# A change to a kernel

A Trainium2 kernel in Tile for eight cores. Each change is traced through the code before it is run; then its result is given, and at the end why.

## The inputs

From the reference program:

~~~python
D_MODEL = 1024
BATCH = 1
SEQ = 256
DEPTH = 2
N_MIXERS = 2
N_HEADS = 16
HEAD_DIM = D_MODEL // N_HEADS
MOBA_BLOCK = 256
MOBA_TOPK = 3
Q_CHUNK = 128
POOL_WINDOWS = (2, 4, 8, 16)
N_POOL_GROUPS = len(POOL_WINDOWS)
POOL_GROUP_DIM = D_MODEL // N_POOL_GROUPS
D_FF = ((8 * D_MODEL // 3 + 127) // 128) * 128
N_ATTN_LAYERS = (DEPTH + N_MIXERS - 1) // N_MIXERS
N_POOL_LAYERS = DEPTH // N_MIXERS
EPS = 1e-6
NEG = -1e30
kernel_name = "hybrid_moba_pool_macaron"
_drawn_inputs = setup_float32
def setup_float32(seed: int = 0) -> dict:
    key = jax.random.key(0)
    ks = jax.random.split(key, 11)
    f32 = jnp.float32
    x = jax.random.normal(ks[0], (BATCH, SEQ, D_MODEL), f32)
    ln_gains = 1.0 + 0.02 * jax.random.normal(ks[1], (DEPTH, 3, D_MODEL), f32)
    ffn_w_gate = jax.random.normal(ks[2], (DEPTH, 2, D_MODEL, D_FF), f32) * D_MODEL ** -0.5
    ffn_w_up = jax.random.normal(ks[3], (DEPTH, 2, D_MODEL, D_FF), f32) * D_MODEL ** -0.5
    ffn_w_down = jax.random.normal(ks[4], (DEPTH, 2, D_FF, D_MODEL), f32) * D_FF ** -0.5
    attn_w_qkv = jax.random.normal(ks[5], (N_ATTN_LAYERS, D_MODEL, 3 * D_MODEL), f32) * D_MODEL ** -0.5
    attn_w_o = jax.random.normal(ks[6], (N_ATTN_LAYERS, D_MODEL, D_MODEL), f32) * D_MODEL ** -0.5
    pool_w = jax.random.normal(ks[7], (N_POOL_LAYERS, N_POOL_GROUPS, POOL_GROUP_DIM, POOL_GROUP_DIM), f32) * POOL_GROUP_DIM ** -0.5
    pool_scale = 1.0 + 0.1 * jax.random.normal(ks[8], (N_POOL_LAYERS, D_MODEL), f32)
    final_gain = 1.0 + 0.02 * jax.random.normal(ks[9], (D_MODEL,), f32)
    return {"x": x, "ln_gains": ln_gains, "ffn_w_gate": ffn_w_gate, "ffn_w_up": ffn_w_up,
            "ffn_w_down": ffn_w_down, "attn_w_qkv": attn_w_qkv, "attn_w_o": attn_w_o,
            "pool_w": pool_w, "pool_scale": pool_scale, "final_gain": final_gain}
def setup_float32(seed=0):
    import zlib
    import numpy as np
    out = dict(_drawn_inputs(seed))
    spreads = {}
    factors = {}
    for name, (base, spread) in spreads.items():
        noise = np.random.default_rng([zlib.crc32(name.encode()), seed]).standard_normal(out[name].shape)
        drawn = base * np.exp(spread * noise) if base else spread * noise
        out[name] = __import__('jax').numpy.asarray(drawn.astype(out[name].dtype))
    for name, factor in factors.items():
        out[name] = (out[name] * factor).astype(out[name].dtype)
    return out
def setup_inputs():
    return {k: jnp.asarray(v).astype(jnp.bfloat16) for k, v in setup_float32(0).items()}
~~~

## The kernel

This version passes the check below.

~~~python
import numpy as np
from concourse import mybir
import concourse.bass as bass
AX = ("core_a", "core_b", "hbm")
D, S, DFF, F = 1024, 256, 2816, 352
EPS = 1e-6
BF = mybir.dt.bfloat16
FP = mybir.dt.float32
ACT = mybir.ActivationFunctionType
ALU = mybir.AluOpType
ENG = mybir.EngineType
def input_shard_spec():
    return {
        "ffn_w_gate": (None, None, None, AX),
        "ffn_w_up": (None, None, None, AX),
        "ffn_w_down": (None, None, AX, None),
        "attn_w_o": (None, None, AX),
        "pool_w": (None, ("core_a", "core_b"), None, "hbm"),
        "pool_scale": (None, AX),
        "final_gain": (AX,),
    }
def _alibi_table():
    q = np.arange(128)[:, None]
    k = np.arange(256)[None, :]
    dist = 128 + q - k
    t = np.zeros((8, 128, 2, 256), np.float32)
    for c in range(8):
        for i in range(2):
            slope = np.float32(2.0 ** (-8.0 * (2 * c + i + 1) / 16))
            t[c, :, i, :] = np.where(dist >= 0, -8 * slope * dist.astype(np.float32), np.float32(-8e30))
    return t
def _pool_table(np_bf):
    t = np.arange(128)[:, None]
    tp = np.arange(128)[None, :]
    out = np.zeros((8, 128, 3, 128), np.float32)
    for c in range(8):
        w = (2, 4, 8, 16)[c // 2]
        d = tp - t
        inwin = (d >= 0) & (d < w)
        out[c, :, 0, :] = np.where(inwin, 1.0 / np.minimum(tp + 1, w), 0.0) - (d == 0)
        out[c, :, 1, :] = np.where(inwin, 1.0 / w, 0.0) - (d == 0)
        d2 = d + 128
        out[c, :, 2, :] = np.where((d2 >= 0) & (d2 < w), 1.0 / w, 0.0)
    return out.astype(np_bf)
def kernel(tc, ins, outs):
    nc = tc.nc
    np_bf = mybir.dt.np(BF) if hasattr(mybir.dt, "np") else None
    if np_bf is None:
        import ml_dtypes
        np_bf = ml_dtypes.bfloat16
    ident_np = np.eye(128, dtype=np.float32)
    t_alibi = nc.inline_tensor(_alibi_table(), name="alibi_tab")
    t_pool = nc.inline_tensor(_pool_table(np_bf), name="pool_tab")
    t_idb = nc.inline_tensor(np.concatenate([ident_np, 0.5 * ident_np], 1).astype(np_bf), name="ident_tab")
    t_idf = nc.inline_tensor(ident_np, name="identf_tab")
    out = outs[0]
    with tc.sbuf_pool(name="sb", bufs=1) as sb, tc.psum_pool(name="ps", bufs=1) as ps:
        cnt = [0]
        ROT = dict(snd=3, s=1, pr=2, dgs=2, ptb=2, o=2, sq=2, xg=4, res=4, resg=4, dg=2, rb=4, gs=2, sl=2, s2=2, a=2,
                   ms=4, vb=2, rc=4, ot=2, sf=2, junk=2, ssrow=4)
        def T(shape, dt, nm):
            cnt[0] += 1
            if nm in ROT:
                return sb.tile(shape, dt, name=f"{nm}_{cnt[0]}", tag=nm, bufs=ROT[nm])
            return sb.tile(shape, dt, name=f"{nm}_{cnt[0]}")
        def P(shape, tag, dt=FP, bufs=1):
            cnt[0] += 1
            return ps.tile(shape, dt, name=f"p{tag}_{cnt[0]}", tag=tag, bufs=bufs)
        idb = T([128, 256], BF, "idb")
        idf = T([128, 128], FP, "idf")
        ident, halfid = idb[:, 0:128], idb[:, 128:256]
        onesf = T([128, 128], FP, "onesf")
        onesb = T([128, 1], BF, "onesb")
        mhalf = T([128, 1], FP, "mhalf")
        ones8 = T([8, 128], BF, "ones8")
        ones1 = T([1, 128], BF, "ones1")
        xt = [T([128, 1024], BF, "xt") for _ in range(2)]
        x0 = [T([128, 8, 128], BF, "x0") for _ in range(2)]
        g0row = T([8, 128], BF, "g0row")
        g0 = T([128, 8], FP, "g0")
        sqj = T([128, 1024], BF, "sqj")
        grow = T([6, 128], BF, "grow")
        prow = T([1, 128], BF, "prow")
        wz = T([128, 512], BF, "wz")
        warm = T([128, 1], FP, "warm")
        gfrow = T([1, 128], BF, "gfrow")
        gcol = T([128, 8], FP, "gcol")
        psg = T([128, 1], FP, "psg")
        pscol = T([128, 1], FP, "pscol")
        gfb = T([128, 128], FP, "gfb")
        alibi = T([128, 2, 256], FP, "alibi")
        pmat = T([128, 3, 128], BF, "pmat")
        wg = [T([128, 8, 384], BF, f"wg{f}") for f in range(4)]
        wu = [T([128, 8, 384], BF, f"wu{f}") for f in range(4)]
        wd = [T([128, 3, 1024], BF, f"wd{f}") for f in range(4)]
        wqkv = T([128, 8, 3, 128], BF, "wqkv")
        wo = T([128, 8, 128], BF, "wo")
        wpool = T([128, 2, 128], BF, "wpool")
        RX = [x0] + [[T([128, 8, 128], BF, f"rx{n}") for _ in range(2)] for n in range(1, 6)]
        RS = [None] + [[T([8, 128], BF, f"rs{n}") for _ in range(2)] for n in range(1, 6)]
        RA = [[T([128, 8, 128], BF, f"ra{n}") for _ in range(2)] for n in range(4)]
        RO = [T([128, 8, 128], BF, "ro") for _ in range(2)]
        RF = [T([128, 8, 65], FP, "rf") for _ in range(2)]
        recvs = [t[:] for g in RX[1:] + RS[1:] + RA for t in g] + [t[:] for t in RO + RF]
        nc.vector.memset(wz[:], 0.0)
        nc.vector.memset(mhalf[:], -0.5)
        dma = nc.sync.dma_start
        dma(out=xt[0][:], in_=ins["x"][0, 0:128, :])
        nc.scalar.dma_start(out=idb[:], in_=t_idb[:, :])
        nc.scalar.dma_start(out=g0row[:], in_=ins["ln_gains"][0, 0].rearrange("(k p) -> k p", k=8))
        nc.scalar.activation(out=warm[:], in_=mhalf[:], func=ACT.Silu)
        def ffn_loads(f):
            l, i = f // 2, f % 2
            g = ins["ffn_w_gate"][l, i].rearrange("(k p) f -> p k f", p=128)
            u = ins["ffn_w_up"][l, i].rearrange("(k p) f -> p k f", p=128)
            r = []
            for w, src in ((wg[f], g), (wu[f], u)):
                for q in range(4):
                    r.append((w[:, 2 * q:2 * q + 2, 0:F], src[:, 2 * q:2 * q + 2, :]))
            for kt in range(3):
                n = 128 if kt < 2 else 96
                r.append((wd[f][0:n, kt, :], ins["ffn_w_down"][l, i, kt * 128:kt * 128 + n, :]))
            return r
        lq = ffn_loads(0)
        for d, src in lq[0:4]:
            dma(out=d, in_=src)
        dma(out=xt[1][:], in_=ins["x"][0, 128:256, :])
        for d, src in lq[4:]:
            dma(out=d, in_=src)
        pid = nc.sync.partition_id()
        dma(out=grow[:], in_=ins["ln_gains"][:, :, bass.ds(pid * 128, 128)].rearrange("l i f -> (l i) f"))
        wq_src = ins["attn_w_qkv"][0].rearrange("(k p) f -> p k f", p=128)
        lq = []
        for j in range(3):
            for q in range(2):
                lq.append((wqkv[:, 4 * q:4 * q + 4, j, :], wq_src[:, 4 * q:4 * q + 4, bass.ds(pid * 128 + j * 1024, 128)]))
        lq.append((alibi[:], t_alibi[bass.ds(pid, 1)].rearrange("o p a b -> (o p) a b")))
        wo_src = ins["attn_w_o"][0].rearrange("(k p) f -> p k f", p=128)
        for q in range(2):
            lq.append((wo[:, 4 * q:4 * q + 4, :], wo_src[:, 4 * q:4 * q + 4, :]))
        lq += ffn_loads(1)
        lq.append((prow[:], ins["pool_scale"][:, :]))
        lq += ffn_loads(2)
        lq.append((wpool[:], ins["pool_w"][0, 0].rearrange("(k p) f -> p k f", p=128)))
        lq.append((pmat[:], t_pool[bass.ds(pid, 1)].rearrange("o p a b -> (o p) a b")))
        lq.append((gfrow[:], ins["final_gain"][:].unsqueeze(0)))
        lq += ffn_loads(3)
        sync_dep = mybir.DependencyInfo(mybir.DependencyClass.Sync, mybir.DependencyReason.DATA)
        last_mm = [None]
        for d, src in lq[:4]:
            dma(out=d, in_=src)
        lq = lq[4:]
        def pump(n=1):
            for _ in range(n):
                if lq:
                    d, src = lq.pop(0)
                    li = dma(out=d, in_=src)
                    if last_mm[0] is not None:
                        tc.add_manual_dep(li.ins, last_mm[0].ins.name, sync_dep, reason="paced load")
        nc.vector.memset(onesb[:], 1.0)
        nc.vector.memset(onesf[:], 1.0)
        nc.vector.memset(ones8[:], 1.0)
        nc.vector.memset(ones1[:], 1.0)
        for f in range(4):
            (nc.vector if f == 0 else nc.gpsimd).memset(wg[f][:, :, F:384], 0.0)
            (nc.vector if f == 0 else nc.gpsimd).memset(wu[f][:, :, F:384], 0.0)
        nc.vector.tensor_copy(out=idf[:], in_=ident)
        pid_pe = nc.tensor.partition_id()
        own = nc.tensor.snap(pid_pe * 128)
        grp2 = nc.tensor.snap((pid_pe // 2) * 2)
        groups = [list(range(8))]
        with tc.collective(replica_groups=groups, shared_outs=recvs, sems=36) as cc, \
                tc.manual_schedule(engines={ENG.PE, ENG.Activation, ENG.DVE, ENG.Pool}):
            sem_i = [0]
            def bcast(dst, src, **kw):
                s = cc.sems[sem_i[0]]
                sem_i[0] += 1
                inc = cc.remote_dma_broadcast_einops(dst, src, remote_sem=s, **kw)
                cc.wait_inc(s, inc, acquire=[dst])
            res = [None, None]
            resg = [None, None]
            rcol = [None, None]
            rbc = [None, None]
            sqt = [None, None]
            def square(h):
                sq = T([128, 128], BF, "sq")
                nc.scalar.activation(out=sq[:], in_=res[h][:], func=ACT.Square, scale=1.0 / 32)
                sqt[h] = sq
            def publish(n, h):
                p = P([1, 128], "m", bufs=2)
                nc.tensor.matmul(p[:], lhsT=onesb[:], rhs=sqt[h][:], start=True, stop=True)
                row = T([1, 128], BF, "ssrow")
                nc.vector.tensor_copy(out=row[:], in_=p[:])
                bcast(RS[n][h][:], row[:], repeat="R p f -> S (R p) f")
            def new_x(n, h, p, col, addg):
                xg = T([128, 128], BF, "xg")
                nc.vector.scalar_tensor_tensor(out=xg[:], in0=p, scalar=col, in1=addg, op0=ALU.mult, op1=ALU.add)
                bcast(RX[n][h][:], xg[:], repeat="R p f -> S p R f")
            def prep_resg(n, h):
                rg = T([128, 128], FP, "resg")
                nc.scalar.activation(out=rg[:], in_=res[h][:], func=ACT.Copy, scale=gcol[:, n:n + 1])
                resg[h] = rg
            def start_ss(h):
                ss = T([128, 1], FP, "ms")
                nc.scalar.activation(out=sqj[:], in_=xt[h][:], func=ACT.Square, scale=1.0 / 32, accum_out=ss[:])
                to_rstd(h, ss[:])
            def start_t(h):
                ps = []
                for q, tag in enumerate(("d2", "s", "m", "m")):
                    p = P([128, 2, 128], tag, dt=BF, bufs=2 if tag == "m" else 1)
                    for k in range(2):
                        c = (q * 2 + k) * 128
                        nc.tensor.transpose(p[:, k, :], xt[h][:, c:c + 128], ident)
                    ps.append(p)
                return ps
            def start_e(h, ps, both=False):
                for q, p in enumerate(ps):
                    if both and q >= 2:
                        for k in range(2):
                            nc.scalar.activation(out=x0[h][:, 2 * q + k, :], in_=p[:, k, :], func=ACT.Copy, scale=g0[:, 2 * q + k:2 * q + k + 1])
                    else:
                        nc.vector.tensor_tensor(out=x0[h][:, 2 * q:2 * q + 2, :], in0=p[:], in1=g0[:, 2 * q:2 * q + 2].unsqueeze(2).to_broadcast([128, 2, 128]), op=ALU.mult)
            def start_res(h):
                p = P([128, 128], "m", dt=BF, bufs=2)
                nc.tensor.transpose(p[:], xt[h][:, bass.ds(own, 128)], ident)
                r = T([128, 128], FP, "res")
                nc.vector.tensor_copy(out=r[:], in_=p[:])
                res[h] = r
            def to_rstd(h, src):
                v = T([128, 1], FP, "ms")
                nc.vector.tensor_scalar(out=v[:], in0=src, scalar1=EPS, scalar2=None, op0=ALU.add)
                rc = T([128, 1], FP, "rc")
                nc.gpsimd.tensor_tensor(out=rc[:], in0=v[:], in1=mhalf[:], op=ALU.pow)
                rcol[h] = rc
            def rstd(n, h):
                p = P([128, 1], "m", bufs=2)
                nc.tensor.matmul(p[:], lhsT=RS[n][h][:], rhs=onesb[0:8, :], start=True, stop=True)
                to_rstd(h, p[:])
            def rstd_b(h):
                p = P([128, 128], "m", bufs=2)
                nc.tensor.matmul(p[:], lhsT=rcol[h][:].to_broadcast([128, 128]), rhs=idf[:], start=True, stop=True)
                rb = T([128, 128], FP, "rb")
                nc.scalar.activation(out=rb[:], in_=p[:], func=ACT.Copy)
                rbc[h] = rb
            def ffn_gu(f, n, h, first=False):
                x = RX[n][h]
                G = P([128, 2, 128], "g")
                G2 = P([128, 4, 128], "d0")
                U = P([128, 2, 128], "u")
                U2 = P([128, 4, 128], "d1")
                a = T([128, 3, 128], BF, "a")
                gs = T([128, 3, 128], BF, "gs")
                sl = T([128, 3, 128], BF, "sl")
                s2 = T([128, 3, 128], BF, "s2")
                def mm(dst, w, m):
                    for k in range(8):
                        last_mm[0] = nc.tensor.matmul(dst, lhsT=w[:, k, m * 128:(m + 1) * 128], rhs=x[:, k, :], start=k == 0, stop=k == 7)
                def mm3(d01, d2, w, inner=None):
                    for k in range(8):
                        if inner and k == 4:
                            inner()
                        for m in range(3):
                            last_mm[0] = nc.tensor.matmul(d01[:, m, :] if m < 2 else d2[:, 0, :], lhsT=w[:, k, m * 128:(m + 1) * 128], rhs=x[:, k, :],
                                                          start=k == 0 and m != 1, stop=k == 7, skip_group_check=True)
                rb = lambda lo, hi: rbc[h][:].unsqueeze(1).to_broadcast([128, hi - lo, 128])
                def gate1(src, lo, hi):
                    nc.vector.tensor_tensor(out=gs[:, lo:hi, :], in0=src, in1=rb(lo, hi), op=ALU.mult)
                    nc.scalar.activation(out=sl[:, lo:hi, :], in_=gs[:, lo:hi, :], func=ACT.Silu)
                def gate2(lo, hi):
                    nc.vector.tensor_tensor(out=s2[:, lo:hi, :], in0=sl[:, lo:hi, :], in1=rb(lo, hi), op=ALU.mult)
                def hidden(src, lo, hi):
                    nc.vector.tensor_tensor(out=a[:, lo:hi, :], in0=src, in1=s2[:, lo:hi, :], op=ALU.mult)
                if first:
                    mm3(G, G2, wg[f], lambda: rstd_b(h))
                    gate1(G[:], 0, 2)
                    gate1(G2[:, 0:1, :], 2, 3)
                    gate2(0, 2)
                    gate2(2, 3)
                    yield
                    mm3(U, U2, wu[f])
                    hidden(U[:], 0, 2)
                    hidden(U2[:, 0:1, :], 2, 3)
                    yield a
                    return
                mm(G[:, 0, :], wg[f], 0)
                pump(2)
                yield
                mm(G[:, 1, :], wg[f], 1)
                rstd_b(h)
                gate1(G[:], 0, 2)
                yield
                mm(G2[:, 0, :], wg[f], 2)
                gate1(G2[:, 0:1, :], 2, 3)
                yield
                gate2(0, 2)
                mm(U[:, 0, :], wu[f], 0)
                gate2(2, 3)
                yield
                mm(U[:, 1, :], wu[f], 1)
                pump(3)
                hidden(U[:], 0, 2)
                yield
                mm(U2[:, 0, :], wu[f], 2)
                hidden(U2[:, 0:1, :], 2, 3)
                yield a
            def ffn_down(f, h, a, mid=None):
                snd = T([128, 8, 128], BF, "snd")
                for lo, hi, tag in ((0, 4, "d0"), (4, 6, "d1"), (6, 8, "d2")):
                    d = P([128, 4, 128], tag)
                    for kts in ((0, 1), (2,)) if lo == 0 else ((0, 1, 2),):
                        for j in range(lo, hi):
                            for kt in kts:
                                n = 128 if kt < 2 else 96
                                last_mm[0] = nc.tensor.matmul(d[:, j - lo, :], lhsT=wd[f][0:n, kt, j * 128:(j + 1) * 128], rhs=a[0:n, kt, :],
                                                              start=kt == 0 and j == lo, stop=kt == 2, skip_group_check=True)
                    if lo == 4:
                        nc.vector.tensor_copy(out=snd[:, 4:6, :], in_=d[:, 0:2, :])
                    else:
                        nc.scalar.activation(out=snd[:, lo:hi, :], in_=d[:, 0:hi - lo, :], func=ACT.Copy)
                    if lo == 4 and mid:
                        mid()
                bcast(RA[f][h][:], snd[:], rearrange="R P S F -> S P R F")
            def ffn_sum(f, n, h):
                p = P([128, 128], "s")
                for r in range(8):
                    nc.tensor.matmul(p[:], lhsT=halfid, rhs=RA[f][h][:, r, :], start=r == 0, stop=r == 7)
                new_x(n, h, p[:], gcol[:, n:n + 1], resg[h][:])
                r2 = T([128, 128], FP, "res")
                nc.vector.tensor_tensor(out=r2[:], in0=p[:], in1=res[h][:], op=ALU.add)
                res[h] = r2
                square(h)
            kT = T([128, 256], BF, "kT")
            vv = [T([128, 128], BF, "v") for _ in range(2)]
            qT = [T([128, 128], BF, "qT") for _ in range(2)]
            def attn_qkv(n, h):
                x = RX[n][h]
                pq = P([128, 3, 128], "g")
                def proj(j):
                    for k in range(8):
                        last_mm[0] = nc.tensor.matmul(pq[:, j, :], lhsT=wqkv[:, k, j, :], rhs=x[:, k, :], start=k == 0, stop=k == 7)
                proj(0)
                pump(2 + (1 - h))
                if h:
                    proj(1)
                rstd(n, h)
                if not h:
                    proj(1)
                for k in range(8):
                    last_mm[0] = nc.tensor.matmul(pq[:, 2, :], lhsT=x[:, k, :], rhs=wqkv[:, k, 2, :], start=k == 0, stop=k == 7)
                rstd_b(h)
                nc.vector.tensor_tensor(out=qT[h][:], in0=pq[:, 0, :], in1=rbc[h][:], op=ALU.mult)
                nc.vector.tensor_tensor(out=kT[:, h * 128:(h + 1) * 128], in0=pq[:, 1, :], in1=rbc[h][:], op=ALU.mult)
                nc.scalar.activation(out=vv[h][:], in_=pq[:, 2, :], func=ACT.Copy, scale=rcol[h][:])
            at = [{}, {}]
            def attn_scores(h):
                nk = 128 * (h + 1)
                s = T([128, 2, 256], FP, "s")
                nmx = T([128, 2], FP, "nmx")
                sm = T([128, 2], FP, "sm")
                rr = T([128, 2], FP, "rr")
                pr = T([128, 2, 256], BF, "pr")
                dgs = T([128, 2, 128], BF, "dgs")
                pss = []
                for i in range(2):
                    p = P([128, 256], "d%d" % i)
                    last_mm[0] = nc.tensor.matmul(p[:, 0:nk], lhsT=qT[h][64 * i:64 * i + 64, :], rhs=kT[64 * i:64 * i + 64, 0:nk], start=True, stop=True)
                    pss.append(p)
                for i in range(2):
                    nc.vector.tensor_tensor_reduce(out=s[:, i, 0:nk], in0=pss[i][:, 0:nk], in1=alibi[:, i, 256 - nk:256], scale=-0.125, scalar=3.0e38, op0=ALU.add, op1=ALU.min, accum_out=nmx[:, i:i + 1])
                    nc.scalar.activation(out=pr[:, i, 0:nk], in_=s[:, i, 0:nk], func=ACT.Exp, bias=nmx[:, i:i + 1], scale=-1.0, accum_out=sm[:, i:i + 1])
                for i in range(2):
                    nc.vector.reciprocal(out=rr[:, i:i + 1], in_=sm[:, i:i + 1])
                    nc.vector.tensor_scalar(out=dgs[:, i, :], in0=ident, scalar1=rr[:, i:i + 1], scalar2=None, op0=ALU.mult)
                at[h].update(pr=pr, dgs=dgs)
            def attn_pt(h):
                pr, dgs = at[h]["pr"], at[h]["dgs"]
                ptb = T([128, 4, 128], BF, "ptb")
                for i in range(2):
                    pt = P([128, 4, 128], "ug"[i])
                    for b in range(h + 1):
                        last_mm[0] = nc.tensor.matmul(pt[:, b, :], lhsT=pr[:, i, b * 128:(b + 1) * 128], rhs=dgs[:, i, :], start=True, stop=True)
                    if i:
                        nc.scalar.activation(out=ptb[:, 2 * i:2 * i + h + 1, :], in_=pt[:, 0:h + 1, :], func=ACT.Copy)
                    else:
                        nc.vector.tensor_copy(out=ptb[:, 2 * i:2 * i + h + 1, :], in_=pt[:, 0:h + 1, :])
                at[h].update(ptb=ptb)
            def attn_pv(h):
                ptb = at[h]["ptb"]
                po = P([128, 128], "s")
                for i in range(2):
                    for b in range(h + 1):
                        last_mm[0] = nc.tensor.matmul(po[64 * i:64 * i + 64, :], lhsT=vv[b][:, 64 * i:64 * i + 64], rhs=ptb[:, 2 * i + b, :], start=b == 0, stop=b == h)
                ot = T([128, 128], BF, "ot")
                nc.vector.tensor_copy(out=ot[:], in_=po[:])
                bcast(RO[h][:], ot[:], repeat="R p f -> S p R f")
            def attn_out(n, h):
                p = P([128, 128], "s")
                for k in range(8):
                    nc.tensor.matmul(p[:], lhsT=wo[:, k, :], rhs=RO[h][:, k, :], start=k == 0, stop=k == 7)
                new_x(n, h, p[:], gcol[:, n:n + 1], resg[h][:])
                r2 = T([128, 128], FP, "res")
                nc.vector.tensor_tensor(out=r2[:], in0=p[:], in1=res[h][:], op=ALU.add)
                res[h] = r2
                square(h)
            zz = [T([128, 128], BF, "z") for _ in range(2)]
            def pool_mix(n, h):
                x = RX[n][h]
                p = P([128, 128], "s")
                for k in range(2):
                    nc.tensor.matmul(p[:], lhsT=x[:, bass.ds(grp2 + k, 1), :].rearrange("p o f -> p (o f)"), rhs=wpool[:, k, :], start=k == 0, stop=k == 1)
                nc.scalar.activation(out=zz[h][:], in_=p[:], func=ACT.Copy, scale=rcol[h][:])
                p2 = P([128, 128], "s")
                nc.tensor.matmul(p2[:], lhsT=zz[h][:], rhs=pmat[:, h, :], start=True, stop=h == 0)
                if h:
                    nc.tensor.matmul(p2[:], lhsT=zz[0][:], rhs=pmat[:, 2, :], start=False, stop=True)
                new_x(n + 1, h, p2[:], psg[:], resg[h][:])
                r2 = T([128, 128], FP, "res")
                nc.vector.scalar_tensor_tensor(out=r2[:], in0=p2[:], scalar=pscol[:], in1=res[h][:], op0=ALU.mult, op1=ALU.add)
                res[h] = r2
                square(h)
            def last_down(f, h, a, mid=None):
                snd = T([128, 8, 128], BF, "snd")
                for lo, hi, tag in ((0, 4, "d0"), (4, 6, "d1"), (6, 8, "d2")):
                    d = P([128, 4, 128], tag)
                    for kt in range(3):
                        n = 128 if kt < 2 else 96
                        nc.tensor.matmul(d[:, 0:hi - lo, :].rearrange("p a b -> p (a b)"), lhsT=a[0:n, kt, :], rhs=wd[f][0:n, kt, lo * 128:hi * 128], start=kt == 0, stop=kt == 2)
                    if lo == 4:
                        nc.vector.tensor_copy(out=snd[:, lo:hi, :], in_=d[:, 0:hi - lo, :])
                    else:
                        nc.scalar.activation(out=snd[:, lo:hi, :], in_=d[:, 0:hi - lo, :], func=ACT.Copy)
                    if lo == 0 and mid:
                        mid()
                bcast(RA[f][h][:], snd[:], rearrange="R P S F -> S P R F")
            def last_sum(f, h):
                p = P([128, 128], "s")
                nc.tensor.matmul(p[:], lhsT=res[h][:], rhs=idf[:], start=True, stop=False)
                for r in range(8):
                    nc.tensor.matmul(p[:], lhsT=halfid, rhs=RA[f][h][:, r, :], start=False, stop=r == 7)
                sf = T([128, 65], FP, "sf")
                junk = T([128, 128], BF, "junk")
                nc.vector.tensor_tensor(out=sf[:, 0:64].bitcast(BF), in0=p[:], in1=gfb[:], op=ALU.mult)
                nc.scalar.activation(out=junk[:], in_=p[:], func=ACT.Square, accum_out=sf[:, 64:65])
                bcast(RF[h][:], sf[:], repeat="R p f -> S p R f")
            def last_norm(h):
                ms = T([128, 1], FP, "ms")
                v = T([128, 1], FP, "ms")
                rc = T([128, 1], FP, "rc")
                o = T([128, 1024], BF, "o")
                ss = RF[h][:, :, 64:65].rearrange("p r o -> p (r o)")
                xb = RF[h][:].rearrange("p r f -> p (r f)").bitcast(BF).rearrange("p (r f) -> p r f", r=8)
                nc.vector.tensor_reduce(out=ms[:], in_=ss, axis=mybir.AxisListType.X, op=ALU.add)
                nc.vector.tensor_scalar(out=v[:], in0=ms[:], scalar1=1.0 / D, scalar2=EPS, op0=ALU.mult, op1=ALU.add)
                nc.gpsimd.tensor_tensor(out=rc[:], in0=v[:], in1=mhalf[:], op=ALU.pow)
                ov = o[:].rearrange("p (r f) -> p r f", r=8)
                nc.vector.tensor_scalar(out=ov[:, 0:5], in0=xb[:, 0:5, 0:128], scalar1=rc[:], scalar2=None, op0=ALU.mult)
                nc.scalar.activation(out=ov[:, 5:8], in_=xb[:, 5:8, 0:128], func=ACT.Copy, scale=rc[:])
                dma(out=out[0, h * 128:(h + 1) * 128, :], in_=o[:])
            pw = P([128, 512], "u")
            for _ in range(7):
                nc.tensor.matmul(pw[:], lhsT=wz[:, 0:128], rhs=wz[:], start=True, stop=True)
            pt = P([128, 8], "m", dt=BF, bufs=2)
            nc.tensor.transpose(pt[:], g0row[:], ident[0:8, 0:8])
            nc.vector.tensor_copy(out=g0[:], in_=pt[:])
            start_ss(0)
            start_e(0, start_t(0))
            def gu(f, n, h, at=None, first=False):
                for i, a in enumerate(ffn_gu(f, n, h, first)):
                    if at and i in at:
                        at[i]()
                return a
            def gains():
                start_res(0)
                start_res(1)
                pt = P([128, 8], "m", dt=BF, bufs=2)
                nc.tensor.transpose(pt[:, 0:6], grow[:], ident[0:6, 0:6])
                nc.vector.tensor_copy(out=gcol[:, 0:6], in_=pt[:, 0:6])
                prep_resg(1, 0)
            hold = []
            def second():
                start_ss(1)
                hold.append(start_t(1))
            def warm_act(func):
                nc.scalar.activation(out=warm[:], in_=mhalf[:], func=func)
            a = gu(0, 0, 0, {0: second}, first=True)
            start_e(1, hold[0], both=True)
            ffn_down(0, 0, a)
            a = gu(0, 0, 1, {0: gains, 2: lambda: ffn_sum(0, 1, 0), 4: lambda: (publish(1, 0), prep_resg(1, 1)), 5: lambda: warm_act(ACT.Exp)})
            ffn_down(0, 1, a)
            prep_resg(2, 0)
            attn_qkv(1, 0)
            attn_scores(0)
            ffn_sum(0, 1, 1)
            attn_pt(0)
            attn_pv(0)
            pump(3)
            publish(1, 1)
            prep_resg(2, 1)
            attn_qkv(1, 1)
            attn_out(2, 0)
            attn_scores(1)
            warm_act(ACT.Silu)
            pump(3)
            publish(2, 0)
            prep_resg(3, 0)
            attn_pt(1)
            attn_pv(1)
            rstd(2, 0)
            pump(2)
            a = gu(1, 2, 0, {2: lambda: (attn_out(2, 1), prep_resg(3, 1)), 4: lambda: publish(2, 1)})
            ffn_down(1, 0, a, mid=lambda: rstd(2, 1))
            a = gu(1, 2, 1, {2: lambda: (ffn_sum(1, 3, 0), prep_resg(4, 0)), 4: lambda: publish(3, 0)})
            ffn_down(1, 1, a, mid=lambda: rstd(3, 0))
            a = gu(2, 3, 0, {2: lambda: (ffn_sum(1, 3, 1), prep_resg(4, 1)), 4: lambda: publish(3, 1)})
            ffn_down(2, 0, a, mid=lambda: rstd(3, 1))
            a = gu(2, 3, 1, {2: lambda: (ffn_sum(2, 4, 0), prep_resg(5, 0)), 4: lambda: publish(4, 0)})
            pt = P([128, 2], "m", dt=BF, bufs=2)
            nc.tensor.transpose(pt[:, 0:1], prow[:], ident[0:1, 0:1])
            nc.vector.tensor_copy(out=pscol[:], in_=pt[:, 0:1])
            nc.vector.tensor_tensor(out=psg[:], in0=pscol[:], in1=gcol[:, 5:6], op=ALU.mult)
            ffn_down(2, 1, a, mid=lambda: rstd(4, 0))
            pool_mix(4, 0)
            ffn_sum(2, 4, 1)
            publish(5, 0)
            pg = P([128, 128], "m", bufs=2)
            nc.tensor.matmul(pg[:], lhsT=ones1[:], rhs=gfrow[:], start=True, stop=True)
            nc.scalar.activation(out=gfb[:], in_=pg[:], func=ACT.Copy)
            prep_resg(5, 1)
            publish(4, 1)
            rstd(5, 0)
            a = gu(3, 5, 0, {1: lambda: rstd(4, 1), 3: lambda: pool_mix(4, 1), 4: lambda: publish(5, 1)})
            pump(99)
            last_down(3, 0, a, mid=lambda: rstd(5, 1))
            a = gu(3, 5, 1, {2: lambda: last_sum(3, 0)})
            last_down(3, 1, a)
            last_norm(0)
            last_sum(3, 1)
            last_norm(1)
~~~

## The check

Each version is built for the chip and then run in the instruction-level simulator with its race detector on. The run must end, and the outputs must be finite and agree with the reference within bounds. A version can fail by a data race, a semaphore race, a deadlock, NaN or inf, wrong values, a read of memory that it has not written, or a refusal by the build. The simulator fills memory that was never written with NaN and refuses most reads of bytes that still belong to an earlier tile. Tile gives a tile its slot at its first write; tiles of one tag take their slots in the order in which the code first writes them, while other ready work may be reordered; a deadlock over slots is found when the kernel is built.

## Change 1, to the kernel above

~~~diff
--- before.py
+++ after.py
@@ -245,9 +245,6 @@
             def ffn_gu(f, n, h, first=False):
                 x = RX[n][h]
                 G = P([128, 2, 128], "g")
-                G2 = P([128, 4, 128], "d0")
-                U = P([128, 2, 128], "u")
-                U2 = P([128, 4, 128], "d1")
                 a = T([128, 3, 128], BF, "a")
                 gs = T([128, 3, 128], BF, "gs")
                 sl = T([128, 3, 128], BF, "sl")
@@ -271,6 +268,9 @@
                 def hidden(src, lo, hi):
                     nc.vector.tensor_tensor(out=a[:, lo:hi, :], in0=src, in1=s2[:, lo:hi, :], op=ALU.mult)
                 if first:
+                    G2 = P([128, 4, 128], "d0")
+                    U = P([128, 2, 128], "u")
+                    U2 = P([128, 4, 128], "d1")
                     mm3(G, G2, wg[f], lambda: rstd_b(h))
                     gate1(G[:], 0, 2)
                     gate1(G2[:, 0:1, :], 2, 3)
@@ -289,18 +289,21 @@
                 rstd_b(h)
                 gate1(G[:], 0, 2)
                 yield
+                G2 = P([128, 4, 128], "d0")
                 mm(G2[:, 0, :], wg[f], 2)
                 gate1(G2[:, 0:1, :], 2, 3)
                 yield
                 gate2(0, 2)
+                U = P([128, 2, 128], "u")
                 mm(U[:, 0, :], wu[f], 0)
                 gate2(2, 3)
                 yield
                 mm(U[:, 1, :], wu[f], 1)
-                pump(3)
                 hidden(U[:], 0, 2)
                 yield
+                U2 = P([128, 4, 128], "d1")
                 mm(U2[:, 0, :], wu[f], 2)
+                pump(3)
                 hidden(U2[:, 0:1, :], 2, 3)
                 yield a
             def ffn_down(f, h, a, mid=None):
@@ -332,25 +335,25 @@
             kT = T([128, 256], BF, "kT")
             vv = [T([128, 128], BF, "v") for _ in range(2)]
             qT = [T([128, 128], BF, "qT") for _ in range(2)]
-            def attn_qkv(n, h):
+            def attn_qkv(n, h, before=None, inner=None):
                 x = RX[n][h]
-                pq = P([128, 3, 128], "g")
-                def proj(j):
+                pq, pk, pv = P([128, 128], "g"), P([128, 128], "d2"), P([128, 128], "u")
+                for j, p in enumerate((pq, pk)):
                     for k in range(8):
-                        last_mm[0] = nc.tensor.matmul(pq[:, j, :], lhsT=wqkv[:, k, j, :], rhs=x[:, k, :], start=k == 0, stop=k == 7)
-                proj(0)
-                pump(2 + (1 - h))
-                if h:
-                    proj(1)
-                rstd(n, h)
-                if not h:
-                    proj(1)
+                        last_mm[0] = nc.tensor.matmul(p[:], lhsT=wqkv[:, k, j, :], rhs=x[:, k, :], start=k == 0, stop=k == 7)
+                    if j == 0 and before:
+                        before()
+                if inner:
+                    inner()
+                else:
+                    rstd_b(h)
                 for k in range(8):
-                    last_mm[0] = nc.tensor.matmul(pq[:, 2, :], lhsT=x[:, k, :], rhs=wqkv[:, k, 2, :], start=k == 0, stop=k == 7)
-                rstd_b(h)
-                nc.vector.tensor_tensor(out=qT[h][:], in0=pq[:, 0, :], in1=rbc[h][:], op=ALU.mult)
-                nc.vector.tensor_tensor(out=kT[:, h * 128:(h + 1) * 128], in0=pq[:, 1, :], in1=rbc[h][:], op=ALU.mult)
-                nc.scalar.activation(out=vv[h][:], in_=pq[:, 2, :], func=ACT.Copy, scale=rcol[h][:])
+                    last_mm[0] = nc.tensor.matmul(pv[:], lhsT=x[:, k, :], rhs=wqkv[:, k, 2, :], start=k == 0, stop=k == 7)
+                if inner:
+                    rstd_b(h)
+                nc.vector.tensor_tensor(out=qT[h][:], in0=pq[:], in1=rbc[h][:], op=ALU.mult)
+                nc.vector.tensor_tensor(out=kT[:, h * 128:(h + 1) * 128], in0=pk[:], in1=rbc[h][:], op=ALU.mult)
+                nc.scalar.activation(out=vv[h][:], in_=pv[:], func=ACT.Copy, scale=rcol[h][:])
             at = [{}, {}]
             def attn_scores(h):
                 nk = 128 * (h + 1)
@@ -368,18 +371,20 @@
                 for i in range(2):
                     nc.vector.tensor_tensor_reduce(out=s[:, i, 0:nk], in0=pss[i][:, 0:nk], in1=alibi[:, i, 256 - nk:256], scale=-0.125, scalar=3.0e38, op0=ALU.add, op1=ALU.min, accum_out=nmx[:, i:i + 1])
                     nc.scalar.activation(out=pr[:, i, 0:nk], in_=s[:, i, 0:nk], func=ACT.Exp, bias=nmx[:, i:i + 1], scale=-1.0, accum_out=sm[:, i:i + 1])
+                at[h].update(pr=pr, dgs=dgs, sm=sm, rr=rr)
+            def attn_norm(h):
+                sm, rr, dgs = at[h]["sm"], at[h]["rr"], at[h]["dgs"]
                 for i in range(2):
                     nc.vector.reciprocal(out=rr[:, i:i + 1], in_=sm[:, i:i + 1])
                     nc.vector.tensor_scalar(out=dgs[:, i, :], in0=ident, scalar1=rr[:, i:i + 1], scalar2=None, op0=ALU.mult)
-                at[h].update(pr=pr, dgs=dgs)
             def attn_pt(h):
                 pr, dgs = at[h]["pr"], at[h]["dgs"]
                 ptb = T([128, 4, 128], BF, "ptb")
                 for i in range(2):
-                    pt = P([128, 4, 128], "ug"[i])
+                    pt = P([128, 4, 128], ("ug" if not h else ("d2", "s"))[i])
                     for b in range(h + 1):
                         last_mm[0] = nc.tensor.matmul(pt[:, b, :], lhsT=pr[:, i, b * 128:(b + 1) * 128], rhs=dgs[:, i, :], start=True, stop=True)
-                    if i:
+                    if i and not h:
                         nc.scalar.activation(out=ptb[:, 2 * i:2 * i + h + 1, :], in_=pt[:, 0:h + 1, :], func=ACT.Copy)
                     else:
                         nc.vector.tensor_copy(out=ptb[:, 2 * i:2 * i + h + 1, :], in_=pt[:, 0:h + 1, :])
@@ -486,30 +491,27 @@
             start_e(1, hold[0], both=True)
             ffn_down(0, 0, a)
             a = gu(0, 0, 1, {0: gains, 2: lambda: ffn_sum(0, 1, 0), 4: lambda: (publish(1, 0), prep_resg(1, 1)), 5: lambda: warm_act(ACT.Exp)})
-            ffn_down(0, 1, a)
+            ffn_down(0, 1, a, mid=lambda: rstd(1, 0))
             prep_resg(2, 0)
-            attn_qkv(1, 0)
+            attn_qkv(1, 0, before=lambda: pump(3))
             attn_scores(0)
             ffn_sum(0, 1, 1)
+            attn_norm(0)
             attn_pt(0)
+            publish(1, 1)
             attn_pv(0)
             pump(3)
-            publish(1, 1)
             prep_resg(2, 1)
-            attn_qkv(1, 1)
-            attn_out(2, 0)
+            attn_qkv(1, 1, inner=lambda: (rstd(1, 1), attn_out(2, 0), pump(2)))
             attn_scores(1)
             warm_act(ACT.Silu)
+            publish(2, 0)
+            attn_norm(1)
+            prep_resg(3, 0)
             pump(3)
-            publish(2, 0)
-            prep_resg(3, 0)
-            attn_pt(1)
-            attn_pv(1)
-            rstd(2, 0)
-            pump(2)
-            a = gu(1, 2, 0, {2: lambda: (attn_out(2, 1), prep_resg(3, 1)), 4: lambda: publish(2, 1)})
-            ffn_down(1, 0, a, mid=lambda: rstd(2, 1))
-            a = gu(1, 2, 1, {2: lambda: (ffn_sum(1, 3, 0), prep_resg(4, 0)), 4: lambda: publish(3, 0)})
+            a = gu(1, 2, 0, {0: lambda: (attn_pt(1), rstd(2, 0)), 1: lambda: attn_pv(1), 4: lambda: (attn_out(2, 1), prep_resg(3, 1)), 5: lambda: publish(2, 1)})
+            ffn_down(1, 0, a)
+            a = gu(1, 2, 1, {0: lambda: rstd(2, 1), 2: lambda: (ffn_sum(1, 3, 0), prep_resg(4, 0)), 4: lambda: publish(3, 0)})
             ffn_down(1, 1, a, mid=lambda: rstd(3, 0))
             a = gu(2, 3, 0, {2: lambda: (ffn_sum(1, 3, 1), prep_resg(4, 1)), 4: lambda: publish(3, 1)})
             ffn_down(2, 0, a, mid=lambda: rstd(3, 1))
~~~

### Trace

1. Hunks in diff order.
- ffn_gu: `G2`, `U`, `U2` (tags d0, u, d1) are created later in the code; `pump(3)` moves from after the `U[:, 1]` matmuls to after the `U2` matmuls.
- attn_qkv: one three-part PSUM tile becomes `pq` g, `pk` d2, `pv` u. The inner pumps become `before` and `inner` callbacks, and `rstd(n, h)` moves to the callers.
- attn_scores: `reciprocal` and `dgs` split off into `attn_norm`.
- attn_pt: for h=1 the tags are d2 and s, and both evacuations run on DVE.
- Main sequence: `rstd(1, 0)` goes into `mid` of ffn_down(0,1), publishes are reordered, and attn_out(2,0) goes inside attn_qkv(1,1). attn_pt(1), rstd(2,0) and attn_pv(1) go into callbacks 0 and 1 of gu(1,2,0). attn_out(2,1) moves to 4, publish(2,1) to 5, rstd(2,1) to callback 0 of gu(1,2,1). One standalone `pump(2)` is gone.

2. PSUM slots. The tags are g, d0, u, d1, d2, s and m twice: eight banks, unchanged. Does a late `P(...)` change anything? A slot is taken at first write, and `G2` is still first written by `mm(G2[:, 0, :], wg[f], 2)`. This closes.

3. Is there a slot cycle around d2, u and g in attention?
- ffn_down(0,1)'s d2 tile is evacuated by ACT before attn_qkv(1,0) writes `pk`.
- pv(1,0) in u is read by the `vv[0]` activation, then attn_pt(0) takes u and g. Both are copied out before attn_qkv(1,1) takes g, d2 and u.
- attn_pt(1) takes d2 after the `kT` read of `pk`. It takes s after attn_out(2,0)'s `p` has been read by `new_x` and the residual add.
- attn_pv(1) takes s after `nc.vector.tensor_copy(out=ptb...)` has read it.
- In gu(1,2,0), G takes g after `qT[1]` reads `pq`; d0 and d1 follow the reduce of scores(1).

Each reader precedes the next writer in code, so no cycle forms.

4. Are the statistics produced before use?
- publish(1,0) runs in callback 4 of gu(0,0,1). `rstd(1, 0)` runs in the later ffn_down, and `rstd_b(0)` after it.
- publish(1,1) runs before attn_pv(0); `rstd(1, 1)` runs in `inner`, then `rstd_b(h)` under `if inner`.
- publish(2,0) precedes gu(1,2,0). Its callback 0 runs `rstd(2, 0)` before `rstd_b(h)`, which follows `mm(G[:, 1, :], ...)`.
- publish(2,1) is at index 5, the last yield, and `rstd(2, 1)` is in callback 0 of the next gu. `sqt[1]` comes from attn_out(2,1) at index 4.

All close.

5. Residuals and rotations. attn_out(2,0) reads `resg[0]` from prep_resg(2,0), before prep_resg(3,0) replaces it. attn_out(2,1) reads `resg[1]` from prep_resg(2,1). The `sq` tag has 2 buffers: the third tile (attn_out(2,0)) needs publish(1,0), and the fourth needs publish(1,1). Both come earlier. `sm` and `rr` are passed in `at[h].update(pr=pr, dgs=dgs, sm=sm, rr=rr)` and read under those names by attn_norm, called for 0 and 1 before attn_pt. The `at` parameter of `gu` is local and does not shadow the list inside attn_pt.

6. Semaphores and engines. There are 10 publishes, 10 new_x, 8 RA, 2 RO and 2 RF: 32 broadcasts against `sems=36`, as before. The order is the same on all cores. The Trainium skill ("PSUM — Partial Sum Buffer") lets VectorE read PSUM, so attn_pt(1)'s two DVE copies are legal. With `pq`, `pk` and `pv` in separate banks, each `start=k == 0` clears only its own group.

7. Pumps. A read waits for a load only if the load comes before it in the code. Does the lost `pump(2)` leave a load behind its reader? The queue holds 6 wqkv, 1 alibi, 2 wo, 11 ffn1, 1 prow, 11 ffn2, 3 (wpool, pmat, gfrow) and 11 ffn3 = 46. Four are issued at once, leaving 42. Numbered from 1:
- 1-2 wqkv j=2; 3 alibi; 4-5 wo.
- 6-9 wg1; 10-13 wu1; 14-16 wd1; 17 prow.
- 18-21 wg2; 22-25 wu2; 26-28 wd2.
- 29 wpool; 30 pmat; 31 gfrow.
- 32-35 wg3; 36-39 wu3; 40-42 wd3.

8. Count in the old code: gu(0,0,1) 5, attn_qkv(1,0) 8, pump(3) 11, attn_qkv(1,1) 13, pump(3) 16, pump(2) 18. The next four gu calls give 23, 28, 33, 38. In gu(3,5,0) the first `pump(2)` gives 40, so wu3 (to 39) is complete before `mm(U[:, 0, :], wu[f], 0)`.

9. Count in the new code: gu(0,0,1) 5, `before` 8, pump(3) 11, `inner` 13, pump(3) 16. Then gu(1,2,0) gives 21, gu(1,2,1) 26, gu(2,3,0) 31 and gu(2,3,1) 36. Checks on the way:
- gu(1,2,0) starts at 16 and needs 6-16: met.
- gu(2,3,0) starts at 26: wg2 and wu2 (to 25) are in, and wd2 (28) is in after its first pump. Met.
- prow 17, wpool 29, pmat 30 and gfrow 31 are met before their readers.

10. gu(3,5,0) starts at 36: wg3 (32-35) is in. After `mm(G[:, 0, :], ...)`, `pump(2)` gives 38. The callbacks rstd(4,1) and pool_mix(4,1) pump nothing. Then `mm(U[:, 0, :], wu[f], 0)` runs k=0..7 with `w[:, k, 0:128]` and f=3. Load 39 is q=3 of wu3, the slice `w[:, 6:8, 0:F]`, and it is still in `lq`. Even the old place of `pump(3)`, after the `U[:, 1]` matmuls, would be too late for `U[:, 0]`. In the new place the U0, U1 and U2 matmuls all precede it.

11. Does another writer fill wu3 at k=6,7? Only `memset(wu[f][:, :, F:384], 0.0)` touches it, columns 352..383. Columns 0..351 have no writer before these reads. The tile has its own unique name and is not in `ROT`, so no other tile used it either. The tile already has a slot through the memset, so the build has no missing slot to stop on. The later DMA is ordered after the reads, which is no race but comes too late: the matmuls read never-written bytes, filled with NaN. U, `a`, RA[3][0] and the output would follow.

12. Weighing. Slots, broadcasts, statistics and residuals close. The load count does not: on every schedule load 39 is issued after the matmuls of gu(3,5,0) that need it. The first bad event should be a read of never-written SBUF in `wu[3][:, 6:8, 0:128]`; the same fault may instead be reported as NaN in the product. The forecast is failure by the unwritten read.

Verdict before the run: it reads memory that it has not written, or goes out of bounds (chance of passing: 3 in 100).

### Result

The version read memory that it had not written, or went out of bounds.

~~~text
concourse.bass_interp.WorkerFailure: Worker process crashed during simulation: 1 (exit code 1), 2 (exit code 1), 3 (exit code 1), 4 (exit code 1), 5 (exit code 1), 6 (exit code 1), 7 (exit code 1), 8 (exit code 1)
Worker 1 raised RuntimeError: Attempt to read data for sbuf tensor wu3_33_132 (id: 38) accessed memory that's uninitialized
(The other workers' errors are in this exception's `raised`, and on stderr.)
~~~

## Trying a fix

Steps 7 to 10 found this fault. In `wu3_33_132`, `wu3_33` is `wu[3]`, the thirty-third `T` tile. The change dropped a standalone `pump(2)`, so 38 loads precede its reads and 39 are needed. The surviving `pump(3)` before `gu(1, 2, 0)` is the nearest printed place.

~~~diff
--- before.py
+++ after.py
@@ -509,5 +509,5 @@
             attn_norm(1)
             prep_resg(3, 0)
-            pump(3)
+            pump(5)
             a = gu(1, 2, 0, {0: lambda: (attn_pt(1), rstd(2, 0)), 1: lambda: attn_pv(1), 4: lambda: (attn_out(2, 1), prep_resg(3, 1)), 5: lambda: publish(2, 1)})
             ffn_down(1, 0, a)
~~~

The counts become 18 before gu(1,2,0), then 23, 28, 33 and 38. The first pump in gu(3,5,0) reaches 40, past load 39, before the first wu3 read. Loads 40 to 42 still come from `pump(99)` before `last_down`. No tile, broadcast or slot is added. Loads 17 and 18 have fresh destinations. The remaining risk is a second fault in the reordered attention, hidden by the crash; the slot and statistics orders recount clean. Chance of passing: 90 in 100.

The patched version passed the check.

The pass bears out that the loads before the `wu[3]` reads were too few; by the count one more was needed, and the patch moves two ahead of them. The patched version was not run on a chip. The patch cures the fault and gives up no part of the change. False in the forecast: "Loads 40 to 42 still come from `pump(99)`". Load 40 comes with the first `pump(2)` of `gu(3, 5, 0)`, 41 and 42 with its `pump(3)`. Another place, untested, is `inner`, with `pump(3)`.

## Why change 1 failed

The rule is Tile's dependency tracking, which follows the order of the code: a read waits only for writes traced before it, and a load traced later is ordered after the read. Before the change, the standalone `pump(2)` after `attn_pv(1)` kept the running total above what these reads need. A chip would be harmed as well: the matmuls would use whatever bytes lie in SBUF.

The trace in hindsight. Steps 9 and 10 decided it. Recounted, the queue of 46, the 42 left, the old sequence to 40, the new one to 38 and the 32 broadcasts all hold.

One slip is in step 10's order: "The callbacks rstd(4,1) and pool_mix(4,1) pump nothing. Then `mm(U[:, 0, :], wu[f], 0)` runs". pool_mix(4,1) is at index 3, after the U0 matmuls; of the two, rstd(4,1) alone runs before them. The count is unchanged.

The result settles step 12's doubt, unwritten read or NaN: the read was refused first. The message names the tensor and not the slice, which rests on the count. The patched version's pass supports, in the simulator, the closings on slots, statistics and residuals. No second fault showed.

To carry over. When a change removes or moves calls that issue queued loads, recount the running total at each reader and compare it with the number of the last load that this reader needs, down to the slice.
